# A change to a kernel

A Trainium2 kernel in raw Bass. Each change is traced through the code before it is run; then its result is given, and at the end why.

## The inputs

From the reference program:

~~~python
D_MODEL = 1024
BATCH = 1
SEQ = 256
DEPTH = 1
CHUNK = 64
D_MIX = D_MODEL
ATTN_HEADS = 8
ATTN_KV_HEADS = 2
HEAD_DIM = 64
ATTN_GROUP = ATTN_HEADS // ATTN_KV_HEADS
WINDOW = 128
WIN_CHUNKS = WINDOW // CHUNK
BAND = (WIN_CHUNKS + 1) * CHUNK
D_ATTN = ATTN_HEADS * HEAD_DIM
D_KV = ATTN_KV_HEADS * HEAD_DIM
POOL_WINDOWS = (2, 4, 8, 16)
POOL_GROUPS = len(POOL_WINDOWS)
D_POOL = D_MIX - D_ATTN
POOL_GROUP_DIM = D_POOL // POOL_GROUPS
D_IN = D_ATTN + 2 * D_KV + D_POOL
REL_BUCKETS = 32
REL_MAX_DIST = 128
PEER_KEYS = 128
PEER_EXPERTS = PEER_KEYS * PEER_KEYS
PEER_HEADS = 8
PEER_TOPK = 16
PEER_QDIM = 256
PEER_HALF = PEER_QDIM // 2
PEER_TOKEN_BLOCK = 128
EPS = 1e-6
NEG_INF = -1e30
N_HEADS = 8
HEAD_DIM_2 = D_MODEL // N_HEADS
ATTN_WIDTH = N_HEADS * HEAD_DIM_2
ROT_DIM = HEAD_DIM_2 // 4
ROPE_THETA = 500000.0
MOBA_BLOCK = 256
MOBA_TOPK = 3
Q_CHUNK = 32
LRU_WIDTH = D_MODEL
LRU_BLOCKS = 4
LRU_BLOCK_WIDTH = LRU_WIDTH // LRU_BLOCKS
CONV_WIDTH = 4
LRU_C = 8.0
def setup_inputs(seed=0):
    out = dict(first_inputs(seed))
    for name, value in second_inputs(seed + 1).items():
        if name != "x":
            out[name + "_2"] = value
    return out
def setup_inputs(seed=0):
    import zlib
    import numpy as np
    out = dict(_drawn_inputs(seed))
    spreads = {}
    factors = {'norm1_g': 3.441,
     'q_norm_g': 8.0,
     'k_norm_g': 8.0,
     'attn_sinks': 8.0,
     'pool_scale': 11.863,
     'norm2_g': 56.696,
     'b_rg_a_2': 64.0,
     'b_rg_i_2': 64.0,
     'rel_bias': 3.382,
     'attn_pre_norm_2': 6.232,
     'attn_post_norm_2': 32.027,
     'conv_b_2': 43.223,
     'mlp_pre_norm_2': 28.8,
     'mlp_post_norm_2': 33.855}
    for name, (base, spread) in spreads.items():
        noise = np.random.default_rng([zlib.crc32(name.encode()), seed]).standard_normal(out[name].shape)
        drawn = base * np.exp(spread * noise) if base else spread * noise
        out[name] = jnp.asarray(drawn.astype(out[name].dtype))
    for name, factor in factors.items():
        out[name] = (out[name] * factor).astype(out[name].dtype)
    return out
~~~

## The kernel

This version passes the check below. Parts that the changes do not touch are left out, as marked.

~~~python
import itertools
import math
from contextlib import ExitStack
import numpy as np
import concourse.bass as bass
from concourse import mybir
F32 = mybir.dt.float32
F32R = mybir.dt.float32r
U32 = mybir.dt.uint32
ALU = mybir.AluOpType
ACT = mybir.ActivationFunctionType
AX = mybir.AxisListType.X
P = 128
SEQ = 256
NT = SEQ // P
D = 1024
NC_ = D // P
EPS = 1e-6
NEG = -1e30
FLT_LOW = -3.0e38
HEADS = 8
# ... lines 22 to 31 left out
SLOTS = NT * TOPK
# ... lines 33 to 50 left out
W_BA, W_BL, W_OUT2, W_MLP, W_END = 90, 98, 106, 114, 178
F_P, F_PQ, F_X2, F_QK2, F_RG, F_G2, F_GATES = 0, 2, 18, 26, 42, 58, 66
F_BA, F_BL, F_UP = 82, 90, 98
C_N1, C_PS, C_AP, C_CW, C_CB, C_BA, C_BI, C_LAM, C_MP, C_QG, C_N2, C_END = 0, 8, 12, 20, 52, 60, 68, 76, 84, 92, 94, 102
def bc(ap, axis, n):
    a = ap.unsqueeze(axis)
    shape = list(a.shape)
    shape[axis] = n
    return a.broadcast_to(shape)
def topk_at(h, t):
    return (2 * h + t if h < 2 else h + 2) * TOPK_STAGES
def gates_at(h, t):
    return 2 * h + t + 1 if h < 2 else h + 3
# ... lines 64 to 80 stand in the diff
        def sb(name, shape, dt=F32):
            return ctx.enter_context(nc.sbuf_tensor(name, shape, dt))
        def sem(name):
            return ctx.enter_context(nc.semaphore(name))
        ps = ctx.enter_context(nc.psum_tensor("ps", [P, 8, 512], F32))
        def banks(b, n=1):
            return ps[:, b:b + n, :].rearrange("p b n -> p (b n)")
        ring = sb("ring", [P, RING, 1024])
        x = sb("x", [P, NT, D])
        xn = sb("xn", [P, NT, D])
        w_hl = sb("w_hl", [P, SPLIT, 2, NC_, P], F32R)
        extra_hl = sb("extra_hl", [P, 2, NC_, P], F32R)
        xT = sb("xT", [P, 2, NC_, SEQ], F32R)
# ... lines 94 to 96 left out
        late_hl = sb("late_hl", [P, 2, 2, NC_, P], F32R)
        yT = sb("yT", [P, 2, NC_, SEQ], F32R)
        with nc.sbuf_tensor("arena2", [P, 6144], F32) as arena2:
            pass
        pq_hl = sb("pq_hl", [P, 2, 2, NC_, P], F32R)
        sb("arena2_upper", [P, 2048])
        bias = sb("bias", [P, HEADS, SEQ])
        causal = sb("causal", [P, SEQ])
        prob = sb("prob", [P, 3072])
        row_gain = sb("row_gain", [P, D])
        ident = sb("ident", [P, P])
        cols = sb("cols", [P, C_END])
        sinks = sb("sinks", [P, HEADS])
        rel_sb = sb("rel_sb", [32, HEADS])
        iota16 = sb("iota16", [P, TOPK])
        ssq = sb("ssq", [P, NT])
        part_ssq = sb("part_ssq", [P, NT])
# ... lines 114 to 119 stand in the diff
        rinv = sb("rinv", [P, NT])
        qk_ss = sb("qk_ss", [P, 2 * 10])
        qk_root = sb("qk_root", [P, 2 * 10])
        qk_inv = sb("qk_inv", [P, 2, 10])
        mx = sb("mx", [P, NT, HEADS])
        negm = sb("negm", [P, NT, HEADS])
        den = sb("den", [P, NT, HEADS])
# ... lines 127 to 131 left out
        def view(buf, at, *dims):
            n = math.prod(dims)
# ... lines 134 to 147 left out
        uv_ring = view(arena, 0, GRING, 2 * D)
# ... lines 149 to 154 left out
        v2 = xn
# ... lines 156 to 160 left out
        rope_cos = bias[0:ROT, 0, :]
        rope_sin = bias[0:ROT, 1, :]
# ... lines 163 to 166 left out
        def prob_group(b, g):
# ... lines 168 to 173 left out
            return bias[:, 2 * g - 8:2 * g - 6, :].rearrange("p a b -> p (a b)")
        bias_flat = bias[:].rearrange("p h k -> p (h k)")
# ... lines 176 to 199 left out
        x_ld = [sem(f"x_ld{t}") for t in range(NT)]
        cols_ld, sinks_ld, pool_ld, row_ld, cst_ld, subk_ld = map(
            sem, ("cols_ld", "sinks_ld", "pool_ld", "row_ld", "cst_ld", "subk_ld"))
        rel_st, bias_ld, out_st = map(sem, ("rel_st", "bias_ld", "out_st"))
        w_ready = [sem(f"w_ready{i}") for i in range(RING)]
        w_used, w_hi, w_lo, rgw_ld = map(sem, ("w_used", "w_hi", "w_lo", "rgw_ld"))
        const_ready = sem("const_ready")
# ... lines 207 to 212 stand in the diff
        qksq_done, v1_done, qkms, qkroot, qkinv_s, qn_done = map(
            sem, ("qksq_done", "v1_done", "qkms", "qkroot", "qkinv_s", "qn_done"))
        rg_done, proj_evac, gated_evac = map(sem, ("rg_done", "proj_evac", "gated_evac"))
        qkT_done, qkT_evac = sem("qkT_done"), sem("qkT_evac")
        pool_mm, q_pool_done, band_mm, pool_evac, pool_lo = map(
            sem, ("pool_mm", "q_pool_done", "band_mm", "pool_evac", "pool_lo"))
        q0_mm, q0_rows, q0_turned, q0_evac = map(sem, ("q0_mm", "q0_rows", "q0_turned", "q0_evac"))
        sc0_done, sc0_evac, half_sq = map(sem, ("sc0_done", "sc0_evac", "half_sq"))
        s_done, s_evac, mx_step, negm_done, exp_done, den_step, p_done = map(
            sem, ("s_done", "s_evac", "mx_step", "negm_done", "exp_done", "den_step", "p_done"))
        pT_done, pT_evac, pv_done, aT_done, aT_lo = map(
            sem, ("pT_done", "pT_evac", "pv_done", "aT_done", "aT_lo"))
        mix_added = sem("mix_added")
        spx, spa = sem("spx"), sem("spa")
        sc_done, sc_evac = sem("sc_done"), sem("sc_evac")
        tk, half_decoded, first_index = sem("tk"), sem("half_decoded"), sem("first_index")
        ex_done, gates_done = sem("ex_done"), sem("gates_done")
        uv_ready = [sem(f"uv_ready{i}") for i in range(GRING)]
        dots_done, gel_done, w_done, diag_made, v_used = map(
            sem, ("dots_done", "gel_done", "w_done", "diag_made", "v_used"))
        x2_done = sem("x2_done")
        last_diag = sem("last_diag")
        v2_act, v2_dve = sem("v2_act"), sem("v2_dve")
        swap_ld = [sem(f"swap_ld{n}") for n in range(2)]
        rope_step, rope_done, g_evac = map(sem, ("rope_step", "rope_done", "g_evac"))
        conv_step, a_done, th_done, lru_step, sqrt_done, hl_done, hid_sq = map(
            sem, ("conv_step", "a_done", "th_done", "lru_step", "sqrt_done", "hl_done", "hid_sq"))
        hl_hi, hl_lo, hid_hi = sem("hl_hi"), sem("hl_lo"), sem("hid_hi")
        gt_step, merged_done, sums_done = sem("gt_step"), sem("merged_done"), sem("sums_done")
        post_step, hid_done = map(sem, ("post_step", "hid_done"))
        def tr_banks(k, t):
            return banks(0 if k == 1 else 2 * t, 2)
        def small(k, t):
            at = 448 + 16 * k + 8 * t
            return banks(7)[:, at:at + HEADS]
        sink_top, row_top, esink = (lambda t: small(0, t)), (lambda t: small(1, t)), (lambda t: small(2, t))
        def turn_bank(b, g):
            return 4 + g % 2 if b else (0, 1, 2, 3, 6, 7)[g]
        def split_pair(n):
            if n in (W_P + 2, W_P + 3):
                return pq_hl[:, n - W_P - 2]
# ... lines 254 to 257 left out
            if n in (W_OUT + 2, W_PQ + 2) or n >= W_MLP and (n - W_MLP) % 16 == 0:
                return extra_hl
            if n >= W_MLP and (n - W_MLP) % 16 == 1:
# ... lines 261 to 276 left out
        passed = {nc.gpsimd.engine: sem("passed_pool"), nc.vector.engine: sem("passed_dve")}
        block = ctx.enter_context(nc.Block())
        @block.sync
        def _(sp_):
            for t in range(NT):
                sp_.dma_start(x[:, t, :], A["x"][:, t, :]).then_inc(x_ld[t], 16)
            for n in range(RING):
                sp_.dma_start(ring[:, n, :], A["weights"][n]).then_inc(w_ready[n], 16)
            def next_weight(n):
                sp_.wait_ge(w_lo, n - RING + 1)
                sp_.dma_start(ring[:, n % RING, :], A["weights"][n]).then_inc(w_ready[n % RING], 16)
            sp_.dma_start(sinks[:], A["sinks"].broadcast_to([P, HEADS])).then_inc(sinks_ld, 16)
            sp_.wait_ge(rel_cp, 1)
            sp_.dma_start(rel_dram, rel_tab[0:HEADS, :]).then_inc(rel_st, 16)
            for n in range(RING, W_X2):
                next_weight(n)
                if n == 10:
                    sp_.dma_start(pool_w[:], A["pool_w"]).then_inc(pool_ld, 16)
                    sp_.dma_start(band[:], A["band"]).then_inc(pool_ld, 16)
                if n == 12:
                    sp_.dma_start(row_gain[:], A["norm2_g"].broadcast_to([P, D])).then_inc(row_ld, 16)
                if n == 14:
                    sp_.dma_start(subk[:], A["subkeys"]).then_inc(subk_ld, 16)
            last = PH * SLOTS - 1
            sp_.wait_ge(uv_ready[last % GRING], 16 * (last // GRING + 1))
            with sp_.Fori(0, (W_END - W_X2) // RING) as j:
                for s in range(RING):
                    n = W_X2 + s
                    sp_.wait_ge(w_lo, j * RING + (n - RING + 1))
                    sp_.dma_start(ring[:, n % RING, :], A["weights"][j * RING + n]).then_inc(w_ready[n % RING], 16)
        @block.gpsimd
        def _(pool):
# ... lines 309 to 311 left out
            pool.memset(eps_col[:], EPS).then_inc(spare_set, 1)
# ... lines 313 to 329 left out
            def gather(h, c):
# ... lines 331 to 333 left out
                pool.indirect_dma_start(uv_slot(n), None, A["peer_uv"],
                                        bass.IndirectOffsetOnAxis(idx_all[:, h, c:c + 1], 0))\
                    .then_inc(uv_ready[n % GRING], 16)
            for h in range(PH):
                for c in range(SLOTS):
# ... lines 339 to 342 left out
                    elif h < 2 and (c == TOPK or c == (h == 0)):
                        pool.wait_ge(half_decoded, 9 * (2 * h + c // TOPK + 1))
                    elif h < 2 and c % (TOPK // 2) == 0:
                        pool.wait_ge(tk, topk_at(h, c // TOPK) + TOPK_STAGES)
                    elif c == 0:
# ... lines 348 to 358 left out
            with pool.Fori(0, (W_MLP - W_X2) // 8 - 1) as i:
                for n in range(W_X2 + 8, W_X2 + 16):
                    split_lo(n, i)
            with pool.Fori(0, (W_END - W_MLP) // 16) as i:
                for n in range(W_MLP, W_MLP + 16):
                    split_lo(n, i, 16)
        @block.scalar
        def _(act):
            act.dma_start(cols[:], A["cols"]).then_inc(cols_ld, 16)
            act.dma_start(onehot[:], A["onehot"]).then_inc(cst_ld, 16)
            act.dma_start(rel_sb[:], A["rel_bias"]).then_inc(cst_ld, 16)
            def square_sum(t, src):
                act.activation(xn[:, t, :], src, ACT.Square, accum_out=ssq[:, t:t + 1]).then_inc(sq_done, 1)
            tables = itertools.count()
            def load_table(func):
# ... lines 374 to 376 left out
                act.activation(root_spare[:], eps_col[:], func).then_inc(table_asked, 1)
            def load_root_table():
                load_table(ACT.Sqrt)
            def square_root(r, t):
                act.wait_ge(sq_done, norm_at(r, t) + 1)
                eps = eps_col[:]
                if r == 1:
                    act.wait_ge(half_sq, 2 * t + 2)
                    eps = half_eps[:, t:t + 1]
                if (r, t) in PARTS:
                    act.wait_ge(part_sq, part_at(r, t) + 2)
                    eps = part_eps[:, t:t + 1]
                act.activation(root[:, t:t + 1], ssq[:, t:t + 1], ACT.Sqrt, bias=eps,
                               scale=1.0 / D).then_inc(root_done, 1)
# ... lines 391 to 397 stand in the diff
            def split_hi(n, i=None, step=8):
                def at(value, scale):
                    return value if i is None else i * scale + value
                act.wait_ge(w_ready[n % RING], at(16 * (n // RING + 1), step // RING * 16))
                if n >= SPLIT and n not in OWN_HOME:
                    act.wait_ge(w_used, at(PRIOR.get(n, n - SPLIT) + 1, step))
                act.activation(split_pair(n)[:, 0], raw(n), ACT.Identity).then_inc(w_hi, 1)
            def evac_xT(k, t, gain, chunks=range(NC_)):
                for c in chunks:
                    if c % 4 == 0:
                        act.wait_ge(tr_done, 4 * k + 2 * t + c // 4 + 1)
                    i = act.activation(xT[:, 0, c, t * P:(t + 1) * P],
                                       tr_banks(k, t)[:, c * P:(c + 1) * P], ACT.Identity,
                                       scale=1.0 if gain is None else cols[:, gain + c:gain + c + 1])
                    if c % 4 == 3:
                        i.then_inc(xT_act, 1)
            def evac_proj(f, dst, func=ACT.Identity, bias=0.0):
                return act.activation(dst, banks(f % 2)[:, 0:SEQ], func, bias=bias)
# ... lines 416 to 419 left out
            square_root(0, 0)
            act.wait_ge(cols_ld, 16)
            split_hi(0)
            square_root(0, 1)
            evac_xT(0, 0, C_N1)
            split_hi(1)
            evac_xT(0, 1, C_N1, range(0, 4))
            split_hi(2)
            evac_xT(0, 1, C_N1, range(4, NC_))
            act.wait_ge(rel_st, 16)
            act.dma_start(bias[:], bass.AP(tensor=rel_dram.tensor, offset=1,
# ... lines 431 to 436 left out
            for t in range(NT):
                act.activation(qk_sq[:, t, 0:512], banks(4 + t), ACT.Square).then_inc(qksq_done, 1)
                act.activation(qk_sq[:, t, 512:640], banks(6 + t)[:, 0:P], ACT.Square).then_inc(qksq_done, 1)
# ... lines 440 to 445 left out
            act.activation(qk_root[:], qk_ss[:], ACT.Sqrt, bias=eps_col[:], scale=1.0 / HD).then_inc(qkroot, 1)
            act.wait_ge(spx, 2)
            act.activation(sp[:, 1, :], sp[:, 0, :], ACT.Exp).then_inc(spa, 1)
            def pool_features(g):
                act.wait_ge(w_used, W_P + g + 1)
                evac_proj(F_P + g, pp[:, g, :]).then_inc(proj_evac, 1)
            act.wait_ge(qkT_done, 1)
            act.activation(qT[:, 0].rearrange("p a b -> p (a b)"), banks(2), ACT.Identity,
                           scale=cols[:, C_QG:C_QG + 1]).then_inc(qkT_evac, 1)
            act.wait_ge(qkT_done, 2)
            act.activation(kT[:], banks(3)[:, 0:SEQ], ACT.Identity,
                           scale=cols[:, C_QG + 1:C_QG + 2]).then_inc(qkT_evac, 1)
# ... lines 458 to 462 left out
            act.activation(qT[:, 1].rearrange("p a b -> p (a b)"), banks(4), ACT.Identity,
                           scale=cols[:, C_QG:C_QG + 1]).then_inc(qkT_evac, 1)
# ... lines 465 to 469 left out
            def exponentials(b, t, midway=None):
                act.wait_ge(negm_done, 2 * b + t + 1)
                for h in range(HEADS):
# ... lines 473 to 475 left out
                    i = act.activation(to, prob_view(t)[:, h, :], ACT.Exp,
                                       bias=negm[:, t, h:h + 1], accum_out=den[:, t, h:h + 1])
# ... lines 478 to 484 left out
            def heads_out(t, kv):
                n = 2 * t + kv
                act.wait_ge(pv_done, n + 1)
                src = banks(n).rearrange("p (c r n) -> p c r n", c=2, r=2)
                for r in range(2):
                    rows = slice(r * HD, (r + 1) * HD)
                    i = act.activation(yT[rows, 0, 2 * kv:2 * kv + 2, t * P:(t + 1) * P], src[rows, :, r, :],
                                       ACT.Identity)
# ... lines 493 to 496 left out
            def pooled_out(t):
                act.wait_ge(band_mm, t + 1)
                for g in range(4):
                    act.activation(yT[:, 0, 4 + g, t * P:(t + 1) * P], banks(1 if t else 6)[:, g * P:(g + 1) * P], ACT.Identity,
                                   scale=cols[:, C_PS + g:C_PS + g + 1]).then_inc(pool_evac, 1)
# ... lines 502 to 514 left out
            def mix_first_square(t):
                act.wait_ge(mix_added, 2 * t + 1)
                act.activation(xn[:, t, 0:512], x[:, t, 0:512], ACT.Square,
                               accum_out=half_ssq[:, t:t + 1]).then_inc(half_sq, 1)
                act.wait_ge(half_sq, 2 * t + 1)
                act.activation(half_eps[:, t:t + 1], half_ssq[:, t:t + 1], ACT.Identity, bias=eps_col[:],
                               scale=1.0 / D).then_inc(half_sq, 1)
            def mix_second_square(t):
                act.wait_ge(mix_added, 2 * t + 2)
                act.activation(xn[:, t, 512:D], x[:, t, 512:D], ACT.Square,
                               accum_out=ssq[:, t:t + 1]).then_inc(sq_done, 1)
                square_root(1, t)
            mix_first_square(0)
            evac_xT(1, 0, C_N2)
            mix_second_square(0)
            pool_rows_out(1)
            def query(m):
                act.wait_ge(w_used, W_PQ + m + 1)
                act.activation(qpT[:, m // 2 % 2, m % 2, :], banks((F_PQ + m) % 2)[:, 0:SEQ],
                               ACT.Identity).then_inc(proj_evac, 1)
# ... lines 535 to 547 left out
            def scores_out(hh):
                act.wait_ge(sc_done, hh)
                act.activation(sc_all[:, hh, :], banks(6 + hh % 2), ACT.Identity).then_inc(sc_evac, 1)
            def gate_exps(h, tiles=range(NT)):
# ... lines 552 to 555 left out
                for t in tiles:
                    act.activation(ex[:, h % 2, t, :], best[:, t, :], ACT.Exp, bias=nbest[:, t:t + 1],
                                   scale=rinv[:, t:t + 1], accum_out=exs[:, h % 2, t:t + 1]).then_inc(ex_done, 1)
            def x2_square(t):
                if t == 0:
                    act.wait_ge(v_used, PH * SLOTS - TOPK)
                    act.activation(xn[:, 0, :], banks(2, 2), ACT.Square, accum_out=ssq[:, 0:1]).then_inc(sq_done, 1)
                else:
                    act.wait_ge(first_half_done, 1)
                    first_half_square(2, 1, banks(4))
                    act.wait_ge(v_used, PH * SLOTS)
                    second_half_square(1, banks(5))
            def weights(n, count, turn):
# ... lines 569 to 574 left out
                act.wait_ge(gel_done, turn)
                for m in range(n, n + count):
                    act.activation(wts[:, turn_cols(m, 1)], gel[:, turn_cols(m, 1)], ACT.Identity,
                                   scale=gates[:, h % 2, m % SLOTS:m % SLOTS + 1]).then_inc(w_done, 1)
                for m in range(n, n + count):
# ... lines 580 to 582 left out
                    act.activation(diag[:, m % GRING, :], ident[:], ACT.Identity,
                                   scale=wts[:, turn_cols(m, 1)]).then_inc(diag_made, 1)
            def pair_weights(h, p):
# ... lines 586 to 590 left out
                if n == PH * SLOTS - LAST:
                    evac_xT(2, 0, C_AP, range(4, 8))
# ... lines 593 to 604 left out
            evac_xT(1, 1, C_N2)
# ... lines 606 to 620 left out
            for h in range(PH):
                for p in range(SLOTS // 2):
# ... lines 623 to 648 left out
                    if h == PH - 1 and p == 0:
                        act.wait_ge(tk, topk_at(PH - 1, 0) + TOPK_STAGES)
                        act.dma_start(rope_cos, A["rope_cos"]).then_inc(cst_ld, 16)
                        act.dma_start(rope_sin, A["rope_sin"]).then_inc(cst_ld, 16)
                    if h == PH - 1 and p == 10:
                        x2_square(0)
                        square_root(2, 0)
                    if h == PH - 1 and p == 13:
                        evac_xT(2, 0, C_AP, range(4))
            load_root_table()
            x2_square(1)
            square_root(2, 1)
            split_hi(W_X2)
            evac_xT(2, 1, C_AP)
            for n in range(W_X2 + 1, W_X2 + AHEAD):
                split_hi(n)
            for m in range(8):
                split_hi(W_X2 + m + AHEAD)
                act.wait_ge(w_used, W_X2 + m + 1)
                act.activation(xc[:, m, :], banks((F_X2 + m) % 2)[:, 0:SEQ], ACT.Identity,
                               scale=cols[:, C_CW + 24 + m:C_CW + 25 + m],
                               bias=cols[:, C_CB + m:C_CB + m + 1]).then_inc(proj_evac, 1)
# ... lines 671 to 674 left out
            def swap_rows(n):
                act.wait_ge(proj_evac, F_QK2 + 8 * n + 8)
                for lo in range(2):
                    swap_half(n, lo)
            for m in range(16):
                split_hi(W_QK2 + m + AHEAD)
                if m == 0:
                    act.dma_start(rg_w, A["rg_weights"]).then_inc(rgw_ld, 16)
                if m == 4:
                    act.dma_start(row_gain[:], A["attn_post"].broadcast_to([P, D])).then_inc(row_ld, 16)
# ... lines 685 to 689 left out
                evac_proj(F_QK2 + m, projT[:, m, :]).then_inc(proj_evac, 1)
            act.wait_ge(proj_evac, F_QK2 + 16)
            for f in range(16):
                dst, col = (Rg, C_BA) if f < 8 else (Ig, C_BI)
                act.wait_ge(rg_done, f + 1)
                evac_proj(F_RG + f, dst[:, f % 8, :], ACT.Sigmoid,
                          cols[:, col + f % 8:col + f % 8 + 1]).then_inc(proj_evac, 1)
# ... lines 697 to 699 left out
            act.wait_ge(proj_evac, F_RG + 16)
            act.wait_ge(rope_done, 1)
            for c in range(8):
                act.activation(a_buf[:, c, :], Rg[:, c, :], ACT.Exp, scale=s8[:, c:c + 1]).then_inc(a_done, 1)
                if c % 4 == 3:
                    split_hi(W_G2 + AHEAD + 1 + c // 4)
            for c in range(8):
                act.wait_ge(a_done, c + 1)
                act.activation(Rg[:, c, :], Rg[:, c, :], ACT.Tanh, scale=s8n[:, c:c + 1]).then_inc(th_done, 1)
# ... lines 709 to 718 left out
            act.activation(projT[:, 24:32, :], projT[:, 24:32, :], ACT.Gelu_apprx_tanh).then_inc(proj_evac, 8)
# ... lines 720 to 724 left out
            def gate_evacs(ms):
                for m in ms:
                    split_hi(W_GATES + m + AHEAD)
                    act.wait_ge(w_used, W_GATES + m + 1)
                    evac_proj(F_GATES + m, projT[:, 32 + m, :], ACT.Sigmoid).then_inc(proj_evac, 1)
            gate_evacs(range(5))
            for turn in range(3):
                evac_probT(1, range(2 * turn, 2 * turn + 2))
                gate_evacs(range(5 + turn, 6 + turn))
# ... lines 734 to 736 left out
            for n, b in enumerate((2, 3, 6, 7)):
                act.wait_ge(pv_done, 4 + n + 1)
                act.activation(yT[:, 0, 2 * n:2 * n + 2, :].rearrange("p a b -> p (a b)"), banks(b),
                               ACT.Identity).then_inc(aT_done, 1)
# ... lines 741 to 743 left out
            act.wait_ge(w_used, W_GATES + 16)
            for m in range(8):
                act.activation(xT[:, 0, m, :], xc[:, m, :], ACT.Identity).then_inc(hl_hi, 1)
                split_hi(W_BA + AHEAD + 1 + m)
            for n in range(W_BA + AHEAD + 9, W_MLP + 2):
                split_hi(n)
# ... lines 750 to 780 stand in the diff
                        split_hi(W_MLP + m + AHEAD, i, 16)
                    elif W_MLP + 16 * i + m + AHEAD < W_END:
                        split_hi(W_MLP + 16 * i + m + AHEAD)
                    if m < 8:
                        act.wait_ge(w_used, i * 16 + (W_MLP + m + 1))
                        act.activation(hid[:, m, :], banks((F_UP + m) % 2)[:, 0:SEQ], ACT.Relu).then_inc(proj_evac, 1)
                        act.wait_ge(hid_sq, i * 8 + (m + 1))
                        act.activation(yT[:, 0, m, :], banks((F_UP + m) % 2)[:, 0:SEQ], ACT.Identity).then_inc(hid_hi, 1)
            with act.Fori(0, 3) as i:
# ... lines 790 to 795 stand in the diff
            for t in range(NT):
                for half in range(2):
                    act.wait_ge(post_step, 4 + 2 * t + half + 1)
                    act.dma_start(out[t][:, HALVES[half]], x[:, t, HALVES[half]]).then_inc(out_st, 16)
            act.wait_ge(out_st, 16 * NT * 2)
        @block.vector
        def _(dve):
            def rstd(r, t):
                dve.wait_ge(root_done, norm_at(r, t) + 1)
                dve.reciprocal(rinv[:, t:t + 1], root[:, t:t + 1]).then_inc(inv_done, 1)
                dve.wait_ge(inv_done, norm_at(r, t) + 1)
            def normalised(t, src=None, with_gain=False):
                if with_gain:
                    for half in range(2):
                        at = slice(half * 512, (half + 1) * 512)
                        dve.scalar_tensor_tensor(out=xn[:, t, at], in0=x[:, t, at], scalar=rinv[:, t:t + 1],
                                                 in1=row_gain[:, at], op0=ALU.mult, op1=ALU.mult).then_inc(xn_done, 1)
                else:
                    dve.tensor_scalar(xn[:, t, :], x[:, t, :] if src is None else src, rinv[:, t:t + 1], None,
                                      ALU.mult).then_inc(xn_done, 1)
            def normalised_halves(t, src):
                for at in HALVES:
                    dve.tensor_scalar(xn[:, t, at], src[:, at], rinv[:, t:t + 1], None, ALU.mult).then_inc(xn_done, 1)
            def split_lo(pair, c, src):
                return dve.tensor_tensor(pair[:, 1, c, :], src, pair[:, 0, c, :].bitcast(F32), ALU.subtract)
            def evac_xT(k, t, gain, chunks=range(NC_)):
                for c in chunks:
                    if c % 4 == 0:
                        dve.wait_ge(xT_act, 4 * k + 2 * t + c // 4 + 1)
                    src = tr_banks(k, t)[:, c * P:(c + 1) * P]
                    i = dve.scalar_tensor_tensor(out=xT[:, 1, c, t * P:(t + 1) * P], in0=src,
                                                 scalar=1.0 if gain is None else cols[:, gain + c:gain + c + 1],
                                                 in1=xT[:, 0, c, t * P:(t + 1) * P].bitcast(F32),
                                                 op0=ALU.mult, op1=ALU.subtract)
                    if c % 4 == 3:
                        i.then_inc(xT_dve, 1)
# ... lines 832 to 836 left out
            rstd(0, 0)
            normalised(0)
            dve.wait_ge(x_ld[1], 16)
            dve.tensor_tensor_reduce(xn[:, 1, :], x[:, 1, :], x[:, 1, :], 1.0, 0.0, ALU.mult, ALU.add,
                                     ssq[:, 1:2]).then_inc(sq_done, 1)
            rstd(0, 1)
            normalised(1)
            evac_xT(0, 0, C_N1, range(0, 4))
            dve.wait_ge(rel_mm, 1)
            dve.tensor_copy(rel_tab[0:HEADS, :], banks(7)[0:HEADS, 0:REL_N]).then_inc(rel_cp, 1)
            evac_xT(0, 0, C_N1, range(4, NC_))
            evac_xT(0, 1, C_N1)
# ... lines 849 to 870 left out
            dve.memset(bias[0:CHUNK, :, 0:CHUNK], NEG)
            dve.memset(bias[CHUNK:P, :, 3 * CHUNK:], NEG).then_inc(const_ready, 1)
# ... lines 873 to 893 left out
            def scores_in(b, t, src, part, scale, add):
                k = P * (t + 1)
                dve.scalar_tensor_tensor(out=prob_view(t)[:, part], in0=src.rearrange("p (h k) -> p h k", k=k),
                                         scalar=scale, in1=add(SEQ - k), op0=ALU.mult, op1=ALU.add).then_inc(s_evac, 1)
# ... lines 898 to 919 left out
            def probabilities(b, t, part=slice(0, HEADS)):
                src = prob_view(t)
                if b == 0 and t == 0:
                    src = banks(5, 2).rearrange("p (h k) -> p h k", k=P)
                dve.tensor_tensor(prob_view(t)[:, part], src[:, part],
# ... lines 925 to 927 left out
            def block1_scores(n, t, part):
                dve.wait_ge(s_done, n + 1)
                scores_in(0, t, banks((5, 2, 6)[n], 2), part, HD ** -0.5, lambda off: bias[:, part, SEQ - 1 - off::-1])
# ... lines 931 to 940 left out
            def heads_lo(t, kv):
                n = 2 * t + kv
                dve.wait_ge(aT_done, n + 1)
                src = banks(n).rearrange("p (c r n) -> p c r n", c=2, r=2)
                for r in range(2):
                    rows = slice(r * HD, (r + 1) * HD)
                    at = (slice(2 * kv, 2 * kv + 2), slice(t * P, (t + 1) * P))
                    i = dve.tensor_tensor(yT[(rows, 1) + at], src[rows, :, r, :],
# ... lines 949 to 971 left out
            evac_xT(1, 0, C_N2)
            for heads in (slice(0, 4), slice(4, 8)):
                probabilities(0, 1, heads)
            dve.wait_ge(row_ld, 16)
            rstd(1, 0)
# ... lines 977 to 998 left out
            def topk_stage(h, stage, tiles=(0, 1), ks=slice(0, TOPK)):
# ... lines 1000 to 1014 left out
                elif stage == 1:
                    for r, t, half in lanes:
                        i = dve.max_index(ixu[:, r, 0:8], vals[:, t, half, 0:8], sc[:, r, :])
                elif stage == 2:
                    for r, t, half in lanes:
                        i = dve.match_replace(scw2[:, r, :], vals[:, t, half, 0:8], sc[:, r, :], FLT_LOW)
                elif stage == 3:
                    for r, t, half in lanes:
                        i = dve.max(vals[:, t, half, 8:16], scw2[:, r, :])
                elif stage == 4:
                    for r, t, half in lanes:
                        i = dve.max_index(ixu[:, r, 8:16], vals[:, t, half, 8:16], scw2[:, r, :])
                elif stage == 5:
# ... lines 1028 to 1031 left out
                elif stage == 6:
                    for t in tiles:
                        i = dve.max(best[:, t, 0:8], cand[:, t, :])
                elif stage == 7:
# ... lines 1036 to 1041 left out
                elif stage == 8:
                    for t in tiles:
                        i = dve.max(best[:, t, 8:16], cand2[:, t, :])
                elif stage == 9:
# ... lines 1046 to 1082 left out
            def next_eight(h, t, steps):
                for k in steps:
                    if k < 4:
                        topk_stage(h, k + 2, (t,))
                    elif k == 4:
# ... lines 1088 to 1104 left out
            def topk_steps(h, p):
# ... lines 1106 to 1108 left out
                elif h == 0 and 5 <= p < 9:
# ... lines 1110 to 1112 left out
                elif h == 0 and p == 11:
                    first_eight(1, 0)
                elif h == 0 and 12 <= p < 16:
                    next_eight(1, 0, NEXT_STEPS[p - 12])
                elif h == 1 and p == 0:
                    first_eight(1, 1)
                elif h == 1 and 1 <= p < 5:
                    next_eight(1, 1, NEXT_STEPS[p - 1])
                elif h == 1 and 5 <= p < 12:
# ... lines 1122 to 1132 left out
            def expert_dot(h, c):
                n = h * SLOTS + c
                u = uv_slot(n)[:, 0:D]
                dve.wait_ge(uv_ready[n % GRING], 16 * (n // GRING + 1))
                dve.tensor_tensor_reduce(u, u, xn[:, c // TOPK, :], 1.0, 0.0, ALU.mult, ALU.add,
# ... lines 1138 to 1140 left out
            def expert_pair(h, p):
# ... lines 1142 to 1148 left out
                else:
                    expert_dot(h, c)
                    last_diagonal(h, c, last)
                    if last == 0:
                        evac_xT(2, 0, C_AP, range(4))
# ... lines 1154 to 1177 left out
            evac_xT(1, 1, C_N2)
            expert_dot(0, 4)
            expert_dot(0, 5)
            for h in range(PH):
                for p in range(SLOTS // 2):
# ... lines 1183 to 1185 left out
                    if h == 0 and p == 5:
                        rstd(1, 1)
# ... lines 1188 to 1194 left out
                    if h == PH - 1 and p == 11:
                        rstd(2, 0)
                        normalised(0, banks(2, 2))
                        keep_sums(0)
                    if h == PH - 1 and p == 15:
                        evac_xT(2, 0, C_AP, range(4, 8))
# ... lines 1201 to 1204 left out
            rstd(2, 1)
            normalised_halves(1, banks(4, 2))
            evac_xT(2, 1, C_AP)
            keep_sums(1)
            for m in range(8):
                for back in (1, 2, 3):
                    if back == 1:
                        dve.wait_ge(proj_evac, F_X2 + m + 1)
# ... lines 1213 to 1259 left out
            dve.wait_ge(proj_evac, F_G2 + 8)
# ... lines 1261 to 1281 left out
            def gained(r, n, t, half):
                if half == 0:
                    dve.wait_ge(part_sq, part_at(r, t) + 1)
                else:
                    dve.wait_ge(sq_done, norm_at(r, t) + 1)
                sums = banks(4 + 2 * t + half)
                dve.tensor_tensor(sums, sums, row_gain[:, HALVES[half]], ALU.mult).then_inc(gained_done, 1)
            def new_x(r, n, t):
                rstd(r, t)
                dve.wait_ge(gained_done, 4 * n + 2 * t + 2)
                for half, at in enumerate(HALVES):
                    dve.scalar_tensor_tensor(out=x[:, t, at], in0=banks(4 + 2 * t + half), scalar=rinv[:, t:t + 1],
                                             in1=x[:, t, at], op0=ALU.mult, op1=ALU.add).then_inc(post_step, 1)
            dve.wait_ge(row_ld, 32)
# ... lines 1296 to 1311 stand in the diff
                    dve.wait_ge(proj_evac, i * 8 + (F_BA + m + 1))
                    dve.tensor_tensor(up, up, hid[:, m, :], ALU.mult).then_inc(hid_sq, 1)
                    dve.wait_ge(hid_hi, i * 8 + (m + 1))
                    split_lo(yT, m, up).then_inc(hid_done, 1)
# ... lines 1316 to 1332 stand in the diff
                        i.then_inc(tr_done, 1)
            def weight(n, turn=None):
                pe.wait_ge(w_lo, n + 1 if turn is None else turn * 8 + (n + 1))
                return split_pair(n)
            def matmul3(dst, lhs, rhs, start, stop):
                pe.matmul(dst, lhs[0], rhs[0], start=start, stop=False)
# ... lines 1339 to 1342 left out
            def product(f, n, rhs, wait, turn=None, chunks=range(NC_)):
                w = weight(n, turn)
                wait()
                for c in chunks:
                    i = matmul3(banks(f % 2)[:, 0:SEQ], parts(w, c), rhs(c),
                                c == 0, c == NC_ - 1)
                if c == NC_ - 1:
                    i.then_inc(w_used, 1)
            xTc = lambda c: parts(xT, c, slice(None))
# ... lines 1352 to 1358 stand in the diff
            evacuated = lambda f, turn=None: (lambda: pe.wait_ge(
                proj_evac, f - 1 if turn is None else turn * 8 + (f - 1)))
            def row_half(w, lhs, t, half, first, last):
                return matmul3(banks(4 + 2 * t + half).rearrange("p (c n) -> p c n", n=P), lhs,
                               parts(w, slice(4 * half, 4 * half + 4)), first, last)
            def row_product(n, lhs, first, last):
# ... lines 1365 to 1395 left out
            for n in range(4):
                w = weight(W_Q + n)
                for t in range(NT):
                    if n % 2 == 0:
                        pe.wait_ge(xT_dve, 2 * t + n // 2 + 1)
# ... lines 1401 to 1416 left out
            def pool_features(g, chunks=range(NC_)):
                product(F_P + g, W_P + g, xTc, evacuated(F_P + g) if g >= 2 else (lambda: None), chunks=chunks)
# ... lines 1419 to 1454 left out
            pool_features(1, range(4, NC_))
# ... lines 1456 to 1465 left out
            pe.wait_ge(proj_evac, F_P + 4)
# ... lines 1467 to 1509 left out
            def keep_busy(count, bank):
                for _ in range(count):
                    pe.matmul(banks(bank)[:, 0:SEQ], ident[:], causal[:], start=True, stop=True)
            head_rows(0)
            def first_queries(t):
                for c in range(NC_):
                    w = weight(W_PQ + c // 4)
                    if c % 4 == 0:
                        pe.wait_ge(xT_dve, 4 + 2 * t + c // 4 + 1)
                    i = matmul3(banks(6 * t)[:, 0:SEQ].rearrange("p (c n) -> p c n", n=P),
                                parts(xT, c, slice(t * P, (t + 1) * P)),
                                parts(w, slice(c % 4 * 2, c % 4 * 2 + 2)), c == 0, c == NC_ - 1)
# ... lines 1522 to 1538 left out
            keep_busy(5, 3)
# ... lines 1540 to 1557 left out
            def query_product(m):
                product(F_PQ + m, W_PQ + m, xTc, evacuated(F_PQ + m))
            def key_scores(m):
                hh, p = m // 2, m % 2
                pe.wait_ge(proj_evac, F_PQ + m + 1)
# ... lines 1563 to 1571 left out
            def expert(n):
# ... lines 1573 to 1578 left out
                for half in range(2):
                    j = pe.matmul(banks(2 + 2 * t + half), diag[:, n % GRING, :],
                                  uv_slot(n)[:, D + half * 512:D + (half + 1) * 512],
# ... lines 1582 to 1615 left out
            keep_busy(4, 6)
            pe.wait_ge(x2_done, 1)
            transposes(2, 1)
            keep_busy(3, 6)
            for m in range(8):
                f = F_X2 + m
                product(f, W_X2 + m, fresh_xTc(2) if m == 0 else xTc,
                        evacuated(f) if m < 2 else (lambda: pe.wait_ge(conv_step, 3 * (m - 1))))
            for m in range(16):
                f = F_QK2 + m
                product(f, W_QK2 + m, xTc,
# ... lines 1627 to 1629 left out
            for kind in range(2):
                for m in range(8):
# ... lines 1632 to 1634 left out
                    pe.wait_ge(proj_evac, f - 1)
# ... lines 1636 to 1640 left out
            def g_product(m):
                product(F_G2 + m, W_G2 + m, xTc,
# ... lines 1643 to 1656 left out
            for c in range(NC_):
                row_product(W_V2 + c, lambda t: parts(xT, c, slice(t * P, (t + 1) * P)), c == 0, c == 7)
            for m in range(5):
                product(F_GATES + m, W_GATES + m, xTc,
# ... lines 1661 to 1663 left out
            for turn in range(3):
                prob_transposes(1, range(2 * turn, 2 * turn + 2))
                product(F_GATES + 5 + turn, W_GATES + 5 + turn, xTc, evacuated(F_GATES + 5 + turn))
# ... lines 1667 to 1676 left out
            for m in range(8, 16):
                product(F_GATES + m, W_GATES + m, xTc, evacuated(F_GATES + m))
            pe.wait_ge(aT_lo, 8)
            for m in range(8):
                product(F_BA + m, W_BA + m, yTc,
                        evacuated(F_BA + m) if m < 2 else (lambda: pe.wait_ge(gated_evac, m - 1)))
            def fresh_hl(c):
                pe.wait_ge(hl_lo, c + 1)
                return xTc(c)
            for m in range(8):
                product(F_BL + m, W_BL + m, xTc if m else fresh_hl,
                        (lambda: pe.wait_ge(merged_done, 3 * (m - 1))) if m >= 2 else (lambda: pe.wait_ge(gated_evac, 8)))
            for c in range(4):
                pe.wait_ge(merged_done, 3 * c + 3)
                row_product(W_OUT2 + c, lambda t: parts(yT, c, slice(t * P, (t + 1) * P)), c == 0, False)
            def merged(c):
                pe.wait_ge(merged_done, 3 * c + 3)
            row_products_by_tile([(W_OUT2 + c, c) for c in range(4, 8)], rows_of_yT, merged)
            keep_busy(2, 2)
            transposes(3, 0)
# ... lines 1697 to 1708 stand in the diff
                    for t in range(NT):
                        for half in range(2):
                            j = row_half(w, parts(yT, m, slice(t * P, (t + 1) * P)), t, half,
                                         i == 0 and m == 0, False)
                    j.then_inc(w_used, 1)
            def hidden(m):
                pe.wait_ge(hid_done, 8 * 3 + m + 1)
            row_products_by_tile([(W_END - 8 + m, m) for m in range(4, 8)], rows_of_yT, hidden)
def t5_buckets():
    rel = REL_LO + np.arange(REL_N)
    n = np.abs(rel)
    large = 8 + (np.log(np.maximum(n, 1).astype(np.float32) / np.float32(8)) / np.float32(math.log(16))
# ... lines 1721 to 1725 left out
def kernel(**inputs):
# ... lines 1727 to 1734 left out
    down = g["w_mlp_down_2"][0].reshape(32, P, D)
    mlp = [t for i in range(4) for t in (up[8 * i:8 * i + 8], down[8 * i:8 * i + 8])]
    stream = [
# ... lines 1738 to 1740 left out
        g["w_out"][0].reshape(8, P, D)[[4, 5, 6, 7, 0, 1, 2, 3]],
# ... lines 1742 to 1746 left out
        w2[:, 2048:3072].reshape(8, P, D),
# ... lines 1748 to 1750 left out
        g["w_out_2"][0].reshape(8, P, D),
# ... lines 1752 to 1766 left out
    arrays = {
        "x": g["x"][0].reshape(NT, P, D).transpose(1, 0, 2),
# ... lines 1769 to 1774 left out
        "mlp_post": g["mlp_post_norm_2"],
# ... lines 1776 to 1791 left out
    out = nc.dram_tensor("out_x", (NT, P, D), F32, kind="ExternalOutput").ap()
    build(nc, aps, out)
    r = _run(nc, [feed], core_ids=[0])
    return r.results[0]["out_x"].reshape(1, SEQ, D)
~~~

## The check

Each version is built for the chip and then run in the instruction-level simulator with its race detector on. The run must end, and the outputs must be finite and agree with the reference within bounds. A version can fail by a data race, a semaphore race, a deadlock, NaN or inf, wrong values, a read of memory that it has not written, or a refusal by the build. The simulator fills memory that was never written with NaN and refuses most reads of bytes that still belong to an earlier tile.

## Change 1, to the kernel above

~~~diff
--- before.py
+++ after.py
@@ -64,17 +64,15 @@
 def xn_at(k, t, half=1):
     if k == 0:
         return t + 1
-    if k == 2:
-        return 7 if t == 0 else 8 + half
-    return (2 if k == 1 else 9) + 2 * t + half + 1
+    return 3 + 2 * t + half if k == 1 else 7 if t == 0 else 8 + half
 def p_at(b, t, hh=0):
     return 4 + t if b else 1 if t == 0 else 2 + hh
 HALVES = [slice(0, 512), slice(512, 1024)]
-PARTS = [(2, 1), (3, 0), (3, 1), (4, 0), (4, 1), (5, 0), (5, 1)]
+PARTS = [(2, 1), (3, 0), (3, 1), (4, 0), (4, 1)]
 def part_at(r, t):
     return 2 * PARTS.index((r, t))
 def norm_at(r, t):
-    return 6 + 2 * t + (r - 3) if r in (3, 4) else 2 * r + t
+    return 2 * r + t
 def build(nc, A, out):
     ctx = ExitStack()
     with ctx:
@@ -114,6 +112,9 @@
         part_eps = sb("part_eps", [P, NT])
         half_ssq = sb("half_ssq", [P, NT])
         half_eps = sb("half_eps", [P, NT])
+        new_ssq = sb("new_ssq", [P, NT])
+        new_mean = sb("new_mean", [P, NT])
+        mlp_eps = sb("mlp_eps", [P, NT])
         root_spare = sb("root_spare", [P, 1])
         eps_col = sb("eps_col", [P, 1])
         root = sb("root", [P, NT])
@@ -207,6 +208,7 @@
         spare_set = sem("spare_set")
         table_asked = sem("table_asked")
         sq_done, root_done, inv_done = map(sem, ("sq_done", "root_done", "inv_done"))
+        new_mean_step = sem("new_mean_step")
         part_sq, gained_done, first_half_done = map(sem, ("part_sq", "gained_done", "first_half_done"))
         xn_done, tr_done, xT_act, xT_dve = map(sem, ("xn_done", "tr_done", "xT_act", "xT_dve"))
         rel_mm, rel_cp = sem("rel_mm"), sem("rel_cp")
@@ -391,7 +393,8 @@
             def first_half_square(r, t, src):
                 act.activation(xn[:, t, 0:512], src, ACT.Square, accum_out=part_ssq[:, t:t + 1]).then_inc(part_sq, 1)
                 act.wait_ge(part_sq, part_at(r, t) + 1)
-                act.activation(part_eps[:, t:t + 1], part_ssq[:, t:t + 1], ACT.Identity, bias=eps_col[:],
+                act.activation(part_eps[:, t:t + 1], part_ssq[:, t:t + 1], ACT.Identity,
+                               bias=mlp_eps[:, t:t + 1] if r == 4 else eps_col[:],
                                scale=1.0 / D).then_inc(part_sq, 1)
             def second_half_square(t, src):
                 act.activation(xn[:, t, 512:D], src, ACT.Square, accum_out=ssq[:, t:t + 1]).then_inc(sq_done, 1)
@@ -750,31 +753,33 @@
             load_root_table()
             def first_sums(n, t):
                 act.wait_ge(sums_done, 3 + 3 * n + 2 * t + 1)
-                first_half_square(3 + 2 * n, t, banks(4 + 2 * t))
+                first_half_square(3 + n, t, banks(4 + 2 * t))
             def second_sums(n, t, last):
                 if t == 0:
                     act.wait_ge(sums_done, 3 + 3 * n + 2)
                 else:
                     act.wait_ge(w_used, last)
                 second_half_square(t, banks(5 + 2 * t))
-                square_root(3 + 2 * n, t)
-            def new_x_square(t):
-                act.wait_ge(post_step, 2 * t + 1)
-                first_half_square(4, t, x[:, t, 0:512])
+                square_root(3 + n, t)
+            def scaled_eps(t):
                 act.wait_ge(post_step, 2 * t + 2)
-                second_half_square(t, x[:, t, 512:D])
-                square_root(4, t)
+                act.activation(xn[:, t, :], x[:, t, :], ACT.Square, accum_out=new_ssq[:, t:t + 1]).then_inc(new_mean_step, 1)
+                act.wait_ge(new_mean_step, 3 * t + 1)
+                act.activation(new_mean[:, t:t + 1], new_ssq[:, t:t + 1], ACT.Identity, bias=eps_col[:],
+                               scale=1.0 / D).then_inc(new_mean_step, 1)
+                act.wait_ge(new_mean_step, 3 * t + 2)
+                act.activation(mlp_eps[:, t:t + 1], new_mean[:, t:t + 1], ACT.Square,
+                               scale=math.sqrt(EPS)).then_inc(new_mean_step, 1)
+                act.wait_ge(new_mean_step, 3 * t + 3)
             first_sums(0, 0)
             second_sums(0, 0, W_OUT2 + 8)
             first_sums(0, 1)
-            new_x_square(0)
             second_sums(0, 1, W_OUT2 + 8)
-            evac_xT(3, 0, C_MP, range(4))
-            new_x_square(1)
-            act.dma_start(row_gain[:], A["mlp_post"].broadcast_to([P, D])).then_inc(row_ld, 16)
-            evac_xT(3, 0, C_MP, range(4, 8))
+            evac_xT(3, 0, C_MP)
             evac_xT(3, 1, C_MP)
             split_hi(W_MLP + 2)
+            act.wait_ge(post_step, 4)
+            act.dma_start(row_gain[:], A["mlp_post"].broadcast_to([P, D])).then_inc(row_ld, 16)
             def mlp_turn(i):
                 for m in range(16):
                     if not isinstance(i, int):
@@ -790,6 +795,8 @@
                 mlp_turn(i)
             mlp_turn(3)
             load_root_table()
+            for t in range(NT):
+                scaled_eps(t)
             for t in range(NT):
                 first_sums(1, t)
                 second_sums(1, t, W_END)
@@ -1296,16 +1303,12 @@
             for half in range(2):
                 gained(3, 0, 0, half)
             new_x(3, 0, 0)
-            gained(3, 0, 1, 0)
-            rstd(4, 0)
-            normalised_halves(0, x[:, 0, :])
-            gained(3, 0, 1, 1)
+            for half in range(2):
+                gained(3, 0, 1, half)
             new_x(3, 0, 1)
-            evac_xT(3, 0, C_MP, range(4))
-            rstd(4, 1)
-            normalised_halves(1, x[:, 1, :])
-            evac_xT(3, 0, C_MP, range(4, 8))
-            evac_xT(3, 1, C_MP)
+            for chunks in (range(4), range(4, 8)):
+                for t in range(NT):
+                    evac_xT(3, t, C_MP, chunks)
             with dve.Fori(0, 4) as i:
                 for m in range(8):
                     up = banks((F_UP + m) % 2)[:, 0:SEQ]
@@ -1316,17 +1319,19 @@
             dve.wait_ge(row_ld, 48)
             for t in range(NT):
                 for half in range(2):
-                    gained(5, 1, t, half)
-                new_x(5, 1, t)
+                    gained(4, 1, t, half)
+                new_x(4, 1, t)
         @block.tensor
         def _(pe):
             def transposes(k, t):
                 for c in range(NC_):
                     if c % 4 == 0 and k == 1:
                         pe.wait_ge(mix_added, 2 * t + c // 4 + 1)
+                    elif c % 4 == 0 and k == 3:
+                        pe.wait_ge(post_step, 2 * t + c // 4 + 1)
                     elif c % 4 == 0:
                         pe.wait_ge(xn_done, xn_at(k, t, c // 4))
-                    src = x if k == 1 else xn
+                    src = x if k in (1, 3) else xn
                     i = pe.transpose(tr_banks(k, t)[:, c * P:(c + 1) * P],
                                      src[:, t, c * P:(c + 1) * P], ident[:])
                     if c % 4 == 3:
@@ -1352,7 +1357,7 @@
             def fresh_xTc(k):
                 def chunk(c):
                     if c % 2 == 0:
-                        pe.wait_ge(xT_dve, 4 * k + 2 + c // 4 + 1)
+                        pe.wait_ge(xT_dve, 4 * k + (2 + c // 4 + 1 if k == 2 else 2 * (c // 4) + 2))
                     return xTc(c)
                 return chunk
             yTc = lambda c: parts(yT, c, slice(None))
@@ -1697,12 +1702,15 @@
             keep_busy(7, 2)
             transposes(3, 1)
             keep_busy(3, 4)
+            for chunks in (range(0, 4), range(4, NC_)):
+                for m in range(2):
+                    product(F_UP + m, W_MLP + m, fresh_xTc(3),
+                            lambda: pe.wait_ge(proj_evac, F_UP + m - 17), chunks=chunks)
             for i in range(4):
-                for m in range(8):
+                for m in range(0 if i else 2, 8):
                     turn = W_MLP + 16 * i
-                    product(F_UP + m, turn + m, fresh_xTc(3) if i == 0 and m == 0 else xTc,
-                            lambda: pe.wait_ge(hid_done, 8 * i + m - 1) if i or m >= 2 else
-                            pe.wait_ge(proj_evac, F_UP + m - 17))
+                    product(F_UP + m, turn + m, xTc, lambda: pe.wait_ge(hid_done, 8 * i + m - 1))
+                turn = W_MLP + 16 * i
                 for m in range(8 if i < 3 else 4):
                     w = weight(turn + 8 + m)
                     pe.wait_ge(hid_done, 8 * i + m + 1)
~~~

### Trace

1. The hunks, in order.
- `xn_at`, `PARTS`, `norm_at`: indices for `xn_done`, `part_sq`, `sq_done`, `root_done` and `inv_done`.
- New [P, 2] buffers `new_ssq`, `new_mean`, `mlp_eps`; new semaphore `new_mean_step`.
- `first_half_square`: the bias becomes `mlp_eps` when r == 4.
- ACT tail: `new_x_square` goes, `scaled_eps` arrives; the order of `evac_xT(3, ..)` and the `row_gain` DMA changes.
- Before the last sums, ACT runs `scaled_eps` for both tiles.
- DVE: the second norm is gone; `evac_xT(3, ..)` runs half by half over both tiles.
- DVE end: `gained(4, ..)`, `new_x(4, ..)`.
- PE: `transposes(3, t)` reads `x` behind `post_step`; `fresh_xTc(3)` has new counts.
- PE: the first two up products run in chunk halves, in banks 0 and 1, and the i = 0 loop starts at m = 2.

2. Indices. For k = 1, the old `xn_at` gave 2 + 2t + half + 1 and the new one gives 3 + 2t + half, the same value. k = 2 stays 7, then 8 + half. For `norm_at`, ACT now issues square roots (3,0), (3,1), (4,0), (4,1), giving indices 6, 7, 8, 9, which match 2r + t. `PARTS` gives `part_at` = 0, 2, 4, 6, 8 in the order the first halves are issued, with two increments each. These agree.

3. Algebra. The hidden value is up times relu(up), so dropping the row factor r from the input drops r² from the output. The final norm then needs EPS / r⁴ = EPS · (mean + EPS)². `new_mean` is `new_ssq`/D + EPS, and `mlp_eps` is Square(sqrt(EPS) · new_mean), which is exactly that. `part_eps` = `part_ssq`/D + `mlp_eps`, then `square_root` adds `ssq`/D. The values hold.

4. New buffers. `new_ssq` is written and waited for with `new_mean_step` 3t + 1, `new_mean` with 3t + 2, `mlp_eps` with 3t + 3. For t = 1 these are 4, 5, 6, and the increments total 3 per tile. Each same-engine read thus has a wait. All operands are SBUF fp32. Could DVE overwrite `x` while `scaled_eps` squares it? `new_x(4, 1, t)` waits for `root_done` from a square root that ACT issues after waiting for both squares. That closes it.

5. `row_gain` reload. ACT waits for `post_step` 4. `new_x(3, 0, 1)` waits for `gained_done` 4, so all four gain multiplies have read the old contents before the DMA. DVE later waits for `row_ld` 48. Closed.

6. Transposes. `transposes(3, 0)` waits for `post_step` 1 and 2, `transposes(3, 1)` for 3 and 4, matching `new_x`'s order of half increments. Targets are `tr_banks(3, t)` = `banks(2 * t, 2)`: tile 0 takes bank 0 (chunks 0-3) and bank 1 (chunks 4-7), tile 1 takes banks 2 and 3. `xn` is no longer an operand here, so ACT's use of it as square scratch does not touch the transposes.

7. `xT_dve` counts. Twelve increments precede k = 3. DVE now issues tile 0 chunks 0-3 (13), tile 1 chunks 0-3 (14), tile 0 chunks 4-7 (15), tile 1 chunks 4-7 (16). `fresh_xTc(3)` waits for 12 + 2·(c//4) + 2: 14 for c = 0 and 2, 16 for c = 4 and 6. ACT's own order is tile 0 whole, tile 1 whole, `xT_act` 13 to 16. DVE's waits are 13, 15, 14, 16, all reachable. As operands, chunks 0-3 of `xT` are complete in both tiles at 14. The right-hand side is safe.

8. Destinations of the early products. F_UP = 98, so m = 0 goes to `banks(98 % 2)` = bank 0 and m = 1 to bank 1, columns 0:256. PE issue order is m = 0 chunks 0-3, m = 1 chunks 0-3, m = 0 chunks 4-7, m = 1 chunks 4-7. Is each bank free when first written?
- Bank 0 held tile 0 chunks 0-3. DVE read them before increment 13, and ACT before that. The wait for 14 covers it.
- Bank 1 holds tile 0 chunks 4-7. DVE reads them in `scalar_tensor_tensor` with `in0=src`, `src = tr_banks(3, 0)[:, c * P:(c + 1) * P]`, c = 4..7, and announces completion only with increment 15. The first matmul of m = 1, `start=True`, waits for `xT_dve` >= 14 at c = 0 and at c = 2. Count 15 is not demanded until c = 4.

9. Does another wait order it? The `wait()` of m = 1 is `proj_evac` >= 98 + 1 - 17 = 82, an ACT increment from the gate evacuations that is long past. `weight(W_MLP + 1)` waits for `w_lo` >= 116; Pool's loops produce that split from ACT's `split_hi`, which is issued before `load_root_table()` and the sums. Some Pool and ACT lines are left out, but none printed ties them to DVE increment 15. `tr_done` is PE's own. `post_step` 4 comes before all of DVE's k = 3 evacuations. The ACT evacuation of bank 1 is ordered: DVE's count 14 needs `xT_act` 15, after ACT's chunks 4-7 of tile 0. Only the DVE read is uncovered. The old code avoided this because its m = 0 product needed 15 and 16 before its chunks finished on the in-order PE, so bank 1 was fully evacuated before m = 1.

10. Consequence. After count 14, DVE starts reading bank 1 chunks 4-7 while PE runs twelve matmuls into bank 0 and then writes bank 1 columns 0:256, where chunks 4 and 5 lie. Timing may or may not let DVE finish first, but no semaphore orders the two. The Trainium skill's PSUM page says that a TensorE write beside a VectorE read of the same bank and quadrant raises `PSUM_COLLISION`, and asks for guards by bank. So even DVE's reads of chunks 6 and 7 at other columns belong to the hazard.

11. The rest. Interleaved groups m = 0 and m = 1 sit in different banks, so `start=True` of one does not clear the other's bits. `w_used` is incremented only when c is 7, once per product. The i = 0 loop from m = 2 waits for `hid_done` 1, and i = 1, m = 0 waits for 7, as before. The counts seem free of deadlock.

12. Weighing: algebra, counters and row buffers close. The one open place is the first write of bank 1 by product F_UP + 1 at `xT_dve` 14 against DVE's reads that end at 15. That lack of order exists on every schedule and should be flagged by the race detector, before any wrong value is compared. The forecast is a data race on PSUM bank 1.

Verdict before the run: it fails with a data race (chance of passing: 5 in 100).

### Result

The version failed with a data race.

~~~text
PsumBankConflict: PSUM bank conflict (core 0): PE WRITE(ps) and the earlier DVE READ(ps) both use PSUM bank 1, partitions 0-31, and nothing orders them: the earlier instruction is DVE instruction #1215 and engine PE is only synchronized with DVE instructions through #1211.
Prior Instruction I-5780 : DVE TensorScalarPtr out=[dt.float32r@xT_set+3840:[[4096, 128], [1, 128]]] in=[dt.float32@ps_set+896:[[4096, 128], [1, 128]], dt.float32@cols_set+91:[[102, 128], [1, 1]], dt.float32@xT_set+1792:[[4096, 128], [1, 128]]] op0=AluOpType.mult reverse0=False op1=AluOpType.subtract reverse1=False apply_transpose=False is_tensor_scalar_addr=False is_scalar_tensor_tensor=True is_tensor_tensor_scan=False negate_second_output=False  update:S[xT_dve]++1
Current Instruction I-9751 :  PE Matmult wait:S[xT_dve]>=14 out=[dt.float32@ps_set+512:[[4096, 128], [1, 256]]] in=[dt.float32r@xT_set:[[4096, 128], [1, 256]], dt.float32r@pq_hl_set:[[4096, 128], [1, 128]]] start_tensor_calc=True stop_tensor_calc=False tile_size=(128, 128) tile_position=(0, 0) 
~~~

## Trying a fix

Steps 8 and 9 found this fault. The prior DVE read at `ps_set+896` is bank 1, chunk 7, instruction #1215, count 15; the PE write at `ps_set+512` waits only for `xT_dve` 14, which covers #1211. Product m = 1 must wait for 15.

~~~diff
--- before.py
+++ after.py
@@ -1705,4 +1705,5 @@
             for chunks in (range(0, 4), range(4, NC_)):
                 for m in range(2):
+                    pe.wait_ge(xT_dve, 14 + m)
                     product(F_UP + m, W_MLP + m, fresh_xTc(3),
                             lambda: pe.wait_ge(proj_evac, F_UP + m - 17), chunks=chunks)
~~~

Count 15 comes after DVE's reads of bank 1, and DVE began them only after `xT_act` 14, so both readers precede the first write. Product m = 0 keeps its 14. DVE reaches 15 without any early product, since both `transposes(3, t)` precede them on PE, so no deadlock arises. The interleaved halves stay. What remains is a later fault that this race hid, such as tolerance in the folded norm. Chance of passing: 88 in 100.

The patched version passed the check.

The patched version passed, so the run confirms that the added count 15 orders the bank 1 write and that no other fault stops this check; it was not run on a chip. The patch cures the fault. It gives up one overlap: the first half of product m = 1 beside DVE's tile 0, chunks 4-7. For m = 0 the added wait repeats the 14 in `fresh_xTc(3)` and adds no order.

## Why change 1 failed

Before the change, DVE finished both halves of tile 0 first, at 13 and 14, and product m = 0 ran whole with waits for 15 and 16. The in-order PE could not reach bank 1 before its readers were done.

The deciding rule is order by bank and quadrant, not only by the bytes of the operand. It is in the message and in the Trainium skill's PSUM page, which gives `PSUM_COLLISION` on a chip when the accesses overlap; the failing version was not run there.

The trace in hindsight. The forecast was right. Step 8 decided it: count 15 "is not demanded until c = 4", while m = 1 writes bank 1 at 14.

Step 9 left open whether unprinted Pool or ACT lines tie the write to count 15; the message settles that nothing orders the pair. The twelve matmuls of step 10 rest on `matmul3`, whose body is partly left out. The algebra and semaphore counts of steps 2 to 7 are supported by the patched version, which keeps them and passes.

To carry over. When an evacuation order or the waits of its consumer are loosened so that products can start on part of the operand, check each wait twice: once for the operand's bytes, and once for the last access by another engine to the PSUM bank and quadrants that the product's first matmul writes.
